# A change to a kernel

A Trainium2 kernel in Tile. Each change is traced through the code before it is run; then its result is given, and at the end why.

## The inputs

From the reference program:

~~~python
D_MODEL = 1024
BATCH = 1
SEQ = 512
DEPTH = 1
HG_HEADS = 8
HG_DK = 128
HG_DV = D_MODEL // HG_HEADS
HG_CHUNK = 64
RET_HEADS = 8
RET_DV = D_MODEL // RET_HEADS
RET_DK = RET_DV // 2
RET_CHUNK = 128
ROPE_BASE = 10000.0
EPS = 1e-6
HG_Q = HG_HEADS * HG_DK
HG_V = HG_HEADS * HG_DV
RET_Q = RET_HEADS * RET_DK
RET_V = RET_HEADS * RET_DV
SPLITS = [HG_Q, HG_Q, HG_V, HG_V, RET_Q, RET_Q, RET_V, RET_V, D_MODEL, D_MODEL]
D_IN = sum(SPLITS)
DEPTH_2 = 2
N_A_LAYERS = DEPTH_2 // 2
N_B_LAYERS = DEPTH_2 - N_A_LAYERS
CONV_WIDTH = 31
HEAD_DIM = 64
N_HEADS = D_MODEL // HEAD_DIM
N_KV_HEADS = N_HEADS // 4
GROUP = N_HEADS // N_KV_HEADS
WINDOW = 128
BLOCK = 128
N_BUCKETS = 32
MAX_DISTANCE = 128
D_FF = -(-8 * D_MODEL // (3 * 256)) * 256
NEG_INF = -1e30
_drawn_inputs = setup_inputs
def setup_inputs(seed=0):
    out = dict(first_inputs(seed))
    for name, value in second_inputs(seed + 1).items():
        if name != "x":
            out[name + "_2"] = value
    return out
def setup_inputs(seed=0):
    import zlib
    import numpy as np
    out = dict(_drawn_inputs(seed))
    spreads = {}
    factors = {'norm_g': 3.268,
     'b_ada': 3.12,
     'hg_lb_logits': 7.003,
     'hg_norm_g': 8.0,
     'ret_norm_g': 8.0,
     'conv_b_pw1_2': 3.627,
     'conv_ln_b_2': 3.868,
     'norm_kv_2': 4.274,
     'sinks_2': 8.0}
    for name, (base, spread) in spreads.items():
        noise = np.random.default_rng([zlib.crc32(name.encode()), seed]).standard_normal(out[name].shape)
        drawn = base * np.exp(spread * noise) if base else spread * noise
        out[name] = __import__('jax').numpy.asarray(drawn.astype(out[name].dtype))
    for name, factor in factors.items():
        out[name] = (out[name] * factor).astype(out[name].dtype)
    return out
~~~

## The kernel

This version passes the check below. Parts that the changes do not touch are left out, as marked.

~~~python
from contextlib import ExitStack
import numpy as np
import concourse.bass as bass
import concourse.tile as tile
from concourse import mybir
from concourse._compat import with_exitstack
F32 = mybir.dt.float32
F32R = mybir.dt.float32r
U8 = mybir.dt.uint8
AF = mybir.ActivationFunctionType
ALU = mybir.AluOpType
AX = mybir.AxisListType
PSUM = bass.MemoryType.PSUM
DRAM = bass.MemoryType.DRAM
P = 128
S = 512
D = 1024
NT = S // P
KD = D // P
EPS = 1e-6
NEG = -1e30
# ... lines 22 to 27 stand in the diff
RET_RATE = 0.6
BKT = 384
def _constants():
    c = {}
    c["ident"] = np.eye(P, dtype=np.float32)
    lv = np.zeros((P, 7, 64), np.float32)
    for i in range(7):
        w = 1 << i
# ... lines 36 to 42 left out
    ang = np.arange(S, dtype=f32)[None, :] * inv[:, None]
# ... lines 44 to 46 left out
    rel = (np.arange(S)[None, :] - np.arange(P)[:, None]).astype(np.float64)
    dec = np.where(rel[:, None, :] >= 0, np.exp(lg[None, :, None] * np.maximum(rel, 0.0)[:, None, :]), 0.0)
    c["decay"] = (0.125 * dec).astype(f32)
# ... lines 50 to 64 left out
def block_kernel(ctx: ExitStack, tc, a, out):
    nc = tc.nc
    sb = ctx.enter_context(tc.tile_pool(name="sb", bufs=1))
    psp = ctx.enter_context(tc.tile_pool(name="psp", bufs=1, space=PSUM))
    drp = ctx.enter_context(tc.tile_pool(name="drp", bufs=1, space=DRAM))
    V, A, G, T = nc.vector, nc.scalar, nc.gpsimd, nc.tensor
    mult, add, sub = ALU.mult, ALU.add, ALU.subtract
    ctx.enter_context(tc.manual_schedule(engines={mybir.EngineType.PE}))
    def const(name, shape, dt=F32):
        return sb.tile(shape, dt, name=name, tag=name)
    def big(name, dt=F32, shape=None):
        return sb.tile(shape or [P, 4096], dt, name=name, tag="big", bufs=7)
# ... lines 77 to 83 stand in the diff
        return psp.tile([P, 512], F32, name=name, tag="mm", bufs=4)
    def aux_ps(name="aux"):
        return psp.tile([P, 512], F32, name=name, tag="aux", bufs=4)
    w_in, w_out = a["w_in"][0], a["w_out"][0]
    w_pw1, w_pw2 = a["conv_w_pw1_2"][0], a["conv_w_pw2_2"][0]
    w_kv, w_q, w_o = a["w_kv_2"], a["w_q_2"][0], a["w_o_2"][0]
    plan = []
    def plan_fm(w, c0):
        plan.append((w, 0, KD, [(c0, P)], None))
    def plan_pair(w, cols, perm):
        for k0 in range(0, KD, 4):
            plan.append((w, k0, 4, cols, perm))
    def plan_tm(w, nk, c0, n=512, k_off=0):
        ch = 1024 // n
        for k0 in range(0, nk, ch):
            plan.append((w, k_off + k0, min(ch, nk - k0), [(c0, n)], None))
    def perm_rot():
        def src(z):
            return lambda t: t.rearrange("p k (h z i) -> p k h z i", h=4, z=2)[:, :, :, z, :]
        def dst(z):
            return lambda t: t.rearrange("p k (z h i) -> p k z h i", h=4, z=2)[:, :, z, :, :]
        return [(src(z), dst(z)) for z in range(2)]
    def perm_q():
        def src(z):
            return lambda t: t.rearrange("p k (z i e) -> p k z i e", z=2, i=2)[:, :, z, :, :]
        def dst(z):
            return lambda t: t.rearrange("p k (i z e) -> p k i z e", z=2, i=2)[:, :, :, z, :]
# ... lines 111 to 121 left out
        for cg in range(2):
            plan_tm(w_in, KD, c0 + cg * 512)
    for cg in range(2):
# ... lines 125 to 128 left out
    for cg in range(2):
        plan_tm(w_pw2, KD, cg * 512)
    def plan_ffn(l):
        base = 0
        for half in FF:
            for m in range(base, base + half):
                plan_fm(a["ffn_w_up_2"][l], m * P)
                plan_fm(a["ffn_w_up_2"][l], DFF + m * P)
            for cg in range(2):
                plan_tm(a["ffn_w_down_2"][l], half, cg * 512, k_off=base)
            base += half
    plan_ffn(0)
    plan_fm(w_kv, 0)
    plan_fm(w_kv, P)
    plan_tm(w_kv, KD, 256, 256)
# ... lines 144 to 146 left out
    for tt in range(2):
        for cg in range(2):
            plan_tm(w_o, 4, cg * 512, k_off=4 * tt)
    plan_ffn(1)
    def load_w(w, k0, nk, cols, perm):
        n = sum(c for _, c in cols)
        w32 = sb.tile([P, nk, n], F32, name="w32", tag="w32", bufs=3)
        wv = w[k0 * P:(k0 + nk) * P, :].rearrange("(k p) n -> p k n", p=P)
        o = 0
        for c0, c in cols:
            nc.sync.dma_start(out=w32[:, :, o:o + c], in_=wv[:, :, c0:c0 + c])
# ... lines 158 to 166 stand in the diff
    taken = [0]
    def take(w, k0, c0):
        i = taken[0]
        taken[0] += 1
        while len(loaded) < min(len(plan), i + 1 + ahead):
            loaded.append(load_w(*plan[len(loaded)]))
        p = plan[i]
        assert p[1] == k0 and p[3][0][0] == c0 and p[0].tensor.name == w.tensor.name and p[0].offset == w.offset, (i, p, k0, c0)
        return loaded[i]
    def mm3(ps, lh, ll, rh, rl, start, stop):
        T.matmul(ps, lhsT=lh, rhs=rh, start=start, stop=False)
        T.matmul(ps, lhsT=lh, rhs=rl, start=False, stop=False)
        T.matmul(ps, lhsT=ll, rhs=rh, start=False, stop=stop)
    def fm_seq(w, tiles, xT, first=0, hook=None):
        xh, xl = xT
        ws, pss = [], []
        for c0, _ in tiles[:first]:
            ws.append(take(w, 0, c0))
            pss.append(mm_ps("fm"))
        for half in range(2):
            for i in range(first):
                hs = slice(half * 256, half * 256 + 256)
                for k in range(KD):
                    mm3(pss[i][:, hs], ws[i][0][:, k, :], ws[i][1][:, k, :], xh[:, k, hs], xl[:, k, hs],
                        k == 0, k == KD - 1)
                if half:
                    tiles[i][1](pss[i])
                if hook:
                    hook(half, i)
                yield
        for c0, evac in tiles[first:]:
            wh, wl = take(w, 0, c0)
            ps = mm_ps("fm")
            for k in range(KD):
                mm3(ps, wh[:, k, :], wl[:, k, :], xh[:, k, :], xl[:, k, :], k == 0, k == KD - 1)
                if k % 2 and k < KD - 1:
                    yield
            evac(ps)
            yield
    def fm_pair(w, c0, xT, evac):
        xh, xl = xT
        ps = [mm_ps(f"pair{m}") for m in range(2)]
# ... lines 209 to 220 left out
    def tm_seq(w, nk, c0, xT, evac, n=512, k_off=0, tail=1, hook=None):
        xh, xl = xT
        ch = 1024 // n
        chunks = [(k0, min(ch, nk - k0)) for k0 in range(0, nk, ch)]
        ps = [mm_ps(f"tm{t}") for t in range(NT)]
        def one(t, k0, k, wt):
            ts = slice(t * P, (t + 1) * P)
            mm3(ps[t][:, :n], xh[:, k0 + k, ts], xl[:, k0 + k, ts], wt[0][:, k, :], wt[1][:, k, :],
                k0 + k == 0, k0 + k == nk - 1)
        for k0, kk in chunks[:-tail]:
            wt = take(w, k_off + k0, c0)
            for k in range(kk):
                for t in range(NT):
                    one(t, k0, k, wt)
                    if t == 1:
                        yield
                yield
        wts = [take(w, k_off + k0, c0) for k0, _ in chunks[-tail:]]
        for t in range(NT):
            for (k0, kk), wt in zip(chunks[-tail:], wts):
                for k in range(kk):
                    one(t, k0, k, wt)
            evac(t, ps[t][:, :n])
            if hook:
                hook(t)
            yield
    side = []
    due = [0.0]
    def step():
        while side:
            try:
                next(side[0])
                return
            except StopIteration:
                side.pop(0)
    def go(gen, rate=0.0):
        for _ in gen:
            due[0] += rate
            while due[0] >= 1.0:
                due[0] -= 1.0
                step()
    def drain():
        while side:
            step()
    def rstd_of(ss, n, scale, name):
        r = small(name, n)
        V.tensor_scalar(out=r, in0=ss, scalar1=scale, scalar2=EPS, op0=mult, op1=add)
        G.tensor_tensor(out=r, in0=r, in1=mhalf[:, :n], op=ALU.pow)
        return r
    def sum_sq(x_t, name, parts=1):
# ... lines 271 to 276 left out
    def new_T(name):
        return big(name + "h", F32R, [P, KD, S]), big(name + "l", F32R, [P, KD, S])
    def transpose_t(src, t, dst):
        h, l = dst
        for q in range(2):
            ps = aux_ps("tr")
            for k in range(4):
                T.transpose(ps[:, k * P:(k + 1) * P], src[:, (4 * q + k) * P:(4 * q + k + 1) * P], ident)
            p3 = ps.rearrange("p (k q) -> p k q", k=4)
            hv, lv = h[:, 4 * q:4 * q + 4, t * P:(t + 1) * P], l[:, 4 * q:4 * q + 4, t * P:(t + 1) * P]
            A.activation(out=hv, in_=p3, func=AF.Copy)
            V.tensor_tensor(out=lv, in0=p3, in1=hv.bitcast(F32), op=sub)
    def transpose_k(src, k, evac):
        ps = aux_ps("tr")
        for t in range(NT):
            T.transpose(ps[:, t * P:(t + 1) * P], src[:, t, k * P:(k + 1) * P], ident)
        evac(k, ps)
    def split_cols(dst, g):
        h, l = dst
        def evac(k, ps):
            A.activation(out=h[:, k, :], in_=ps, func=AF.Copy, scale=g(k))
            V.scalar_tensor_tensor(out=l[:, k, :], in0=ps, scalar=g(k), in1=h[:, k, :].bitcast(F32),
                                   op0=mult, op1=sub)
        return evac
    def split_plain(dst):
        h, l = dst
        def evac(k, ps):
            A.activation(out=h[:, k, :], in_=ps, func=AF.Copy)
# ... lines 305 to 311 stand in the diff
    for t in range(NT):
        nc.sync.dma_start(out=xt[:, t, :], in_=a["x"][0, t * P:(t + 1) * P, :])
    cT = const("cT", [P, 8])
    nc.scalar.dma_start(out=cT, in_=a["c"].rearrange("o (p k) -> p (o k)", k=8))
    ident = const("ident", [P, P])
    nc.scalar.dma_start(out=ident, in_=a["ident"])
    ones = const("ones", [P, P])
    V.memset(ones, 1.0)
    mhalf = const("mhalf", [P, 32])
    V.memset(mhalf, -0.5)
    vecs = {}
    def vectors(part, items, eng):
        n = sum(c for _, _, c in items)
        vrow = scr(f"vrow{part}", (P, P))
        vcol = const(f"vcol{part}", [P, n])
        o = 0
        for name, ap, c in items:
            src = ap.rearrange("l (r q) -> (l r) q", q=P) if len(ap.shape) == 2 else ap.rearrange("(r q) -> r q", q=P)
# ... lines 330 to 341 stand in the diff
    omlb = const("omlb", [P, 8])
    l0, l1 = vecs["lb"][:, 0:8], vecs["lb"][:, 8:16]
    V.tensor_tensor(out=lbm, in0=l0, in1=l1, op=ALU.max)
    V.tensor_tensor(out=lbe[:, 0:8], in0=l0, in1=lbm, op=sub)
    V.tensor_tensor(out=lbe[:, 8:16], in0=l1, in1=lbm, op=sub)
    A.activation(out=lbe, in_=lbe, func=AF.Exp)
    V.tensor_tensor(out=lbm, in0=lbe[:, 0:8], in1=lbe[:, 8:16], op=add)
    V.reciprocal(lbm, lbm)
    V.tensor_tensor(out=lb, in0=lbe[:, 0:8], in1=lbm, op=mult)
    V.tensor_scalar(out=omlb, in0=lb, scalar1=-1.0, scalar2=1.0, op0=mult, op1=add)
    sgc = small("sgc", 8)
    A.activation(out=sgc, in_=cT, func=AF.Sigmoid)
    V.tensor_tensor(out=cT, in0=cT, in1=sgc, op=mult)
# ... lines 355 to 358 left out
    def ada_load(cols):
        w = big("wad", shape=[P, 8, 512])
        n = 512 // len(cols)
        for k0 in range(0, 8, 4):
            for i, c0 in enumerate(cols):
                nc.sync.dma_start(out=w[:, k0:k0 + 4, i * n:(i + 1) * n], in_=wa[:, k0:k0 + 4, c0:c0 + n])
        return w
    def ada_sums(w, name):
        pt = aux_ps("adat")
        for g in range(4):
            T.matmul(pt[g * 32:(g + 1) * 32, :], lhsT=cpad[:, g, :], rhs=w[:, 4 + g, :], start=True, stop=True)
        sv, st = scr(name + "v"), scr(name + "t")
        V.tensor_scalar(out=sv, in0=w[:, 0, :], scalar1=cT[:, 0:1], scalar2=None, op0=mult)
        for k in range(1, 4):
            V.scalar_tensor_tensor(out=sv, in0=w[:, k, :], scalar=cT[:, k:k + 1], in1=sv, op0=mult, op1=add)
        A.activation(out=st, in_=pt, func=AF.Copy)
        return sv, st
    xn = big("xn", shape=[P, NT, D])
    for t in range(NT):
        r = rstd_of(sum_sq(xt[:, t, :], "n1s"), 1, 1.0 / D, "n1r")
        A.activation(out=xn[:, t, :], in_=xt[:, t, :], func=AF.Copy, scale=r[:, 0:1])
    scol = const("scol", [P, 16])
    hT = new_T("hT")
    def evac_h(k, ps):
        t = scr("hs")
        A.activation(out=t, in_=ps, func=AF.Identity, scale=scol[:, 8 + k:9 + k], bias=scol[:, k:k + 1])
        A.activation(out=hT[0][:, k, :], in_=t, func=AF.Copy)
        V.tensor_tensor(out=hT[1][:, k, :], in0=t, in1=hT[0][:, k, :].bitcast(F32), op=sub)
    vh = big("vh", shape=[P, NT, D])
    def evac_v(dst, cg):
# ... lines 389 to 425 stand in the diff
    nc.gpsimd.dma_start(out=lvf, in_=a["lvl"])
    for i in range(7):
        V.tensor_copy(lvl[:, i, :].rearrange("p (o n) -> p o n", o=8),
                      lvf[:, i, :].rearrange("p (o n) -> p o n", o=1).to_broadcast([P, 8, 64]))
    oA = big("oA", shape=[P, NT, D])
    def chain(g, hg):
        ft, kt, qt, at = hg[:, 0, :], hg[:, 1, :], hg[:, 2, :], hg[:, 3, :]
        for j in range(2):
            pa = aux_ps("a0")
            for i in range(4):
                o = j * 512 + i * P
                T.matmul(pa[:, i * P:(i + 1) * P], lhsT=kt[:, o:o + P], rhs=qt[:, o:o + P], start=True, stop=True)
            V.tensor_tensor(out=at[:, j * 512:(j + 1) * 512].rearrange("p (i t) -> p i t", i=4),
                            in0=pa.rearrange("p (i t) -> p i t", i=4),
                            in1=ident.rearrange("p (o t) -> p o t", o=1).to_broadcast([P, 4, P]), op=mult)
        V.tensor_tensor(out=qt, in0=qt, in1=ft, op=mult)
        yield
        tot = ft
        off = {}
        c = 1
        while True:
# ... lines 447 to 478 left out
            if c <= 64:
# ... lines 480 to 485 left out
                tot = nt
# ... lines 487 to 505 left out
    for g in range(4):
        hg = big("hg", shape=[P, 4, 1024])
        def ev_f(j, g=g, hg=hg):
            def ev(ps):
                h = 2 * g + j
                js = slice(j * 512, (j + 1) * 512)
                sg = scr("sgf")
# ... lines 513 to 517 left out
        def ev_q(j, hg=hg):
            def ev(ps):
                sg = scr("sgq")
# ... lines 521 to 528 left out
    qkt = big("qkt", shape=[P, 2, 2, 2, S])
    def rotate(dst):
        got = {}
        def ev(m, ps):
            x1, x2 = scr(f"rx{m}1"), scr(f"rx{m}2")
# ... lines 534 to 538 left out
            r1, r2 = scr("r1"), scr("r2")
            V.tensor_tensor(out=r1, in0=got[0][0], in1=got[1][1], op=sub)
            V.tensor_tensor(out=r2, in0=got[0][1], in1=got[1][0], op=add)
            for hh in range(4):
                for z, r in ((0, r1), (1, r2)):
                    p0 = (hh % 2) * 64 + z * 32
                    nc.sync.dma_start(out=dst[p0:p0 + 32, hh // 2, :], in_=r[hh * 32:(hh + 1) * 32, :])
        return ev
    for ni, base in ((0, 4 * D), (1, 4 * D + 512)):
        for gp in range(2):
            go(fm_pair(w_in, base + gp * 256, hT, rotate(qkt[:, ni, gp])), HG_RATE)
    rv = big("rv", shape=[P, NT, D])
    for cg in range(2):
        go(tm_seq(w_in, KD, 5 * D + cg * 512, hT, evac_v(rv, cg)), HG_RATE)
# ... lines 553 to 562 stand in the diff
            sts[h] = [st[0][:, 0:512], st[1][:, 0:384], st[2][:, 0:256], st[2][:, 256:384]]
            for j in range(4):
                n = 512 - j * P
                pa = aux_ps("rs")
                T.matmul(pa[:, :n], lhsT=kh[:, j * P:(j + 1) * P], rhs=qh[:, j * P:], start=True, stop=True)
                V.tensor_tensor(out=sts[h][j], in0=pa[:, :n], in1=dec[:, :n], op=mult)
        def outputs(h):
            po = aux_ps("ro")
            for t in range(4):
                for s in range(t + 1):
# ... lines 573 to 581 stand in the diff
            outputs(h)
            yield
    def head_norm(o, g_ap, name):
        ss = small(name + "ss", 32)
        for t in range(NT):
            sq = mid("sq")
            A.activation(out=sq, in_=o[:, t, :], func=AF.Square)
            V.tensor_reduce(out=ss[:, t * 8:(t + 1) * 8], in_=sq.rearrange("p (h e) -> p h e", h=8), axis=AX.X, op=add)
        r = rstd_of(ss, 32, 1.0 / P, name + "r")
        gr = bcast_row(name + "g", g_ap)
        for t in range(NT):
            o3 = o[:, t, :].rearrange("p (h e) -> p h e", h=8)
            r3 = r[:, t * 8:(t + 1) * 8].rearrange("p (h e) -> p h e", e=1)
            G.tensor_tensor(out=o3, in0=o3, in1=r3.to_broadcast([P, 8, P]), op=mult)
            G.tensor_tensor(out=o[:, t, :], in0=o[:, t, :], in1=gr, op=mult)
    head_norm(oA, a["hg_norm_g"][0], "hn")
    def ev_gate(o, cg, silu):
        def ev(t, ps):
            sg = scr("gs")
            A.activation(out=sg, in_=ps, func=AF.Sigmoid)
            if silu:
                V.tensor_tensor(out=sg, in0=ps, in1=sg, op=mult)
            ov = o[:, t, cg * 512:(cg + 1) * 512]
            V.tensor_tensor(out=ov, in0=ov, in1=sg, op=mult)
        return ev
    gb = bcast_row("gb", a["b_ada"][0, 2 * D:])
# ... lines 608 to 616 stand in the diff
            js = slice(j * 512, (j + 1) * 512)
            V.tensor_tensor(out=gb[:, js], in0=pg, in1=gb[:, js], op=add)
            yield
    wdT = const("wdT", [P, KD, 4, 8])
# ... lines 621 to 633 stand in the diff
                T.transpose(pw[:, k * 32:(k + 1) * 32], wd[:, (4 * q + k) * P:(4 * q + k + 1) * P], ident[:32, :32])
            for k in range(4):
                V.tensor_copy(wdT[:, 4 * q + k].rearrange("p s b -> p b s"),
                              pw[:, k * 32:(k + 1) * 32].rearrange("p (b s) -> p b s", s=4))
        wds = drp.tile([4, KD, P, 8], F32, name="wds", tag="wds")
        for s in range(4):
            nc.gpsimd.dma_start(out=wds[s].rearrange("i f b -> f i b"), in_=wdT[:, :, s, :])
        for s in range(4):
            nc.gpsimd.dma_start(out=wcol[s * 32:(s + 1) * 32].rearrange("p i (g b) -> p (i g) b", b=8),
                                in_=wds[s].rearrange("i (g f) b -> f (i g) b", f=32))
# ... lines 644 to 652 stand in the diff
        go(tm_seq(w_in, KD, 7 * D + cg * 512, hT, ev_gate(oA, cg, False)), RET_RATE)
    drain()
    head_norm(oB, a["ret_norm_g"][0], "rn")
    for cg in range(2):
        go(tm_seq(w_in, KD, 6 * D + cg * 512, hT, ev_gate(oB, cg, True)))
    x = big("x2", shape=[P, NT, D])
    for t in range(NT):
        nc.sync.dma_start(out=x[:, t, :], in_=a["x"][0, t * P:(t + 1) * P, :])
    mT = new_T("mT")
    def ev_m(cg):
        g = ev_gate(oB, cg, False)
        def ev(t, ps):
            g(t, ps)
            cs_ = slice(cg * 512, (cg + 1) * 512)
            V.tensor_tensor(out=oA[:, t, cs_], in0=oA[:, t, cs_], in1=oB[:, t, cs_], op=add)
        return ev
    def m_transposes(ks):
        for k in ks:
            transpose_k(oA, k, split_plain(mT))
            yield
    go(tm_seq(w_in, KD, 8 * D, hT, ev_m(0)))
    m0 = tm_seq(w_in, KD, 8 * D + 512, hT, ev_m(1))
    next(m0), next(m0)
    side.append(m_transposes(range(4)))
    go(m0, 0.3)
    drain()
    def residual(cg, scale=None):
        def ev(t, ps):
            xv = x[:, t, cg * 512:(cg + 1) * 512]
# ... lines 682 to 688 left out
    def norm_row(x_t, g_row, name, dst=None):
        ss = sum_sq(x_t, name + "s", 2)
        s1 = small(name + "t", 1)
        V.tensor_tensor(out=s1, in0=ss[:, 0:1], in1=ss[:, 1:2], op=add)
        r = rstd_of(s1, 1, 1.0 / D, name + "r")
        d = mid(name) if dst is None else dst
        V.scalar_tensor_tensor(out=d, in0=x_t, scalar=r[:, 0:1], in1=g_row, op0=mult, op1=mult)
        return d
    def last_projection(gens, dst, g_row, pre=None):
# ... lines 698 to 701 left out
        def hook(t):
# ... lines 703 to 705 left out
            if t >= 2:
                transpose_t(xs[t - 2], t - 2, dst)
        go(gens(1, ev, hook))
        def rest(half, i):
            if half == 0 and i < 2:
                transpose_t(xs[2 + i], 2 + i, dst)
        return rest
    fgr = bcast_row("fgr", a["final_g"])
    cvT = new_T("cvT")
    side.append(m_transposes(range(4, 8)))
    wo0 = tm_seq(w_out, KD, 0, mT, residual(0, gb))
    for _ in range(5):
        next(wo0)
    drain()
    go(wo0)
    nmr = bcast_row("nmr", a["norm_mix_2"][0])
    xs = {}
    def wo_hook(t):
        xv = norm_row(x[:, t, :], fgr, "fg", dst=x[:, t, :])
        xs[t] = norm_row(xv, nmr, "nx")
        if t >= 3:
            transpose_t(xs[t - 3], t - 3, cvT)
    go(tm_seq(w_out, KD, 512, mT, residual(1, gb), tail=2, hook=wo_hook))
    transpose_t(xs[1], 1, cvT)
# ... lines 730 to 738 stand in the diff
        G.memset(apad[:, i, :30], 0.0)
        G.memset(apad[:, i, 30 + S:], 0.0)
    taps = []
    def on_vector(i, ap_):
        acc = aux_ps("acc")
        def tap(j):
            w = wdT[:, i, j % 4, j // 4:j // 4 + 1]
            if j == 0:
                V.tensor_scalar(out=acc, in0=ap_[:, 0:S], scalar1=w, scalar2=col("b_dw", i), op0=mult, op1=add)
            else:
                V.scalar_tensor_tensor(out=yc[:, i, :] if j == TAPS - 1 else acc, in0=ap_[:, j:j + S], scalar=w,
                                       in1=acc, op0=mult, op1=add)
        for j in range(TAPS):
            taps.append(lambda j=j: tap(j))
    ptaps = []
    def on_pool(i, ap_):
        def tap(j):
            w = wdT[:, i, j % 4, j // 4:j // 4 + 1]
            if j == 0:
                A.activation(out=yc[:, i, :], in_=ap_[:, 0:S], func=AF.Identity, scale=w, bias=col("b_dw", i))
            else:
                pr = scr("pr")
                A.activation(out=pr, in_=ap_[:, j:j + S], func=AF.Copy, scale=w)
                G.tensor_tensor(out=yc[:, i, :], in0=yc[:, i, :], in1=pr, op=add)
        for j in range(TAPS):
            ptaps.append(lambda j=j: tap(j))
    def on_tensor(i, ap_):
        ad = drp.tile([P, S + 32], F32, name="ad", tag="ad", bufs=2)
        nc.sync.dma_start(out=ad, in_=ap_)
        rt = big("rt", shape=[P, 4, S + 28])
        for s in range(4):
            nc.sync.dma_start(out=rt[s * 32:(s + 1) * 32, :, :],
                              in_=ad[:, s:s + S + 28].rearrange("(g f) u -> f g u", g=4))
        wg = mid("wg", (P, 32, 32))
        G.tensor_tensor(out=wg, in0=m32.rearrange("p (o f) -> p o f", o=1).to_broadcast([P, 32, 32]),
                        in1=wcol[:, i, :].rearrange("p (n o) -> p n o", o=1).to_broadcast([P, 32, 32]), op=mult)
        def products():
            py = aux_ps("py")
            for b in range(8):
                for g in range(4):
# ... lines 779 to 788 stand in the diff
        box = {}
        def ev_a(ps, box=box):
# ... lines 791 to 800 stand in the diff
                on_pool(i, ap_)
            else:
                late.append(on_tensor(i, ap_))
# ... lines 804 to 809 stand in the diff
            n += 1
            for _ in range(2 if n % 4 else 1):
                if taps:
                    taps.pop(0)()
            for _ in range(1):
                if ptaps:
# ... lines 816 to 861 stand in the diff
        wu, wdn = a["ffn_w_up_2"][l], a["ffn_w_down_2"][l]
        base = 0
        for hf, half in enumerate(FF):
            hh = big("hidh", F32R, [P, 8, S])
            hl = big("hidl", F32R, [P, 8, S])
            tl = []
            for i in range(half):
                box = {}
                def ev_g(ps, box=box):
                    sg = scr("fs")
                    A.activation(out=sg, in_=ps, func=AF.Sigmoid)
                    V.tensor_tensor(out=sg, in0=ps, in1=sg, op=mult)
                    box["s"] = sg
                def ev_u(ps, i=i, box=box, hh=hh, hl=hl):
                    hd = scr("hd")
                    V.tensor_tensor(out=hd, in0=ps, in1=box["s"], op=mult)
                    A.activation(out=hh[:, i, :], in_=hd, func=AF.Copy)
                    V.tensor_tensor(out=hl[:, i, :], in0=hd, in1=hh[:, i, :].bitcast(F32), op=sub)
                tl += [((base + i) * P, ev_g), (DFF + (base + i) * P, ev_u)]
            go(fm_seq(wu, tl, fT, first=3 if hf == 0 else 0, hook=first_hook if hf == 0 else None))
            def gens(cg, ev, hook, base=base, half=half, hh=hh, hl=hl, hf=hf):
                return tm_seq(wdn, half, cg * 512, (hh, hl), ev, k_off=base, hook=hook,
                              tail=2 if hf == 2 and cg else 1)
# ... lines 885 to 889 left out
            base += half
    fT0 = new_T("fT0")
    rest0 = last_projection(lambda cg, ev, hook: tm_seq(w_pw2, KD, cg * 512, sT, ev, hook=hook, tail=2 if cg else 1),
                            fT0, bcast_row("nf0", a["norm_ffn_2"][0]))
# ... lines 894 to 896 left out
    def bias_rows():
        oh = scr("oh", (32, BKT))
        nc.gpsimd.dma_start(out=oh, in_=a["onehot"])
        ng = scr("ng", (16, BKT))
# ... lines 901 to 903 left out
        nc.gpsimd.dma_start(out=snk, in_=bass.AP(tensor=sap.tensor, offset=sap.offset, ap=[[0, P], [1, 16]]))
        pb = aux_ps("pb")
        T.matmul(pb[:16, :BKT], lhsT=rb, rhs=oh, start=True, stop=True)
        V.tensor_tensor(out=ng, in0=pb[:16, :BKT], in1=ng, op=add)
        nc.gpsimd.dma_start(out=brow, in_=ng.rearrange("h (o v) -> h o v", o=1).to_broadcast([16, P, BKT]))
    an = [None] * NT
    def last_ffn0(gens):
        bias_rows()
        go(gens(0, residual(0), None))
        def hook(t):
# ... lines 914 to 941 stand in the diff
    qTb = big("qTb", shape=[P, 4, 2, S])
    def q_proj(tt):
        for ip in range(2):
            def ev(m, ps, ip=ip):
                A.activation(out=qTb[:, tt * 2 + ip, m, :], in_=ps, func=AF.Copy)
            yield from fm_pair(w_q, tt * 512 + ip * 128, aT, ev)
    groups = [(kv, n) for kv in range(4) for n in range(NT)]
    live, scs = {}, {}
    def att_a(i):
# ... lines 951 to 955 left out
        sc = mid("sc", (P, 4, 256))
        scs[i] = sc
        for hp in range(2):
            pa = aux_ps("sc")
            for m in range(2):
                T.matmul(pa[:, m * nk:(m + 1) * nk], lhsT=qTb[rows, tt * 2 + hp, m, n * P:(n + 1) * P],
                         rhs=kT[rows, tt, (n - 1) * P + k0:(n + 1) * P], start=True, stop=True)
            V.scalar_tensor_tensor(out=sc[:, 2 * hp:2 * hp + 2, k0:],
                                   in0=pa[:, :2 * nk].rearrange("p (m k) -> p m k", m=2), scalar=0.125,
                                   in1=bias[:, kv * 4 + 2 * hp:kv * 4 + 2 * hp + 2, k0:], op0=mult, op1=add)
        m4, es, sm = small("m4", 4), small("es", 4), small("sm", 4)
        sk = snk[:, kv * 4:kv * 4 + 4]
        V.tensor_reduce(out=m4, in_=sc[:, :, k0:], axis=AX.X, op=ALU.max)
        V.tensor_tensor(out=m4, in0=m4, in1=sk, op=ALU.max)
        V.tensor_tensor(out=es, in0=sk, in1=m4, op=sub)
        V.tensor_scalar(out=m4, in0=m4, scalar1=-1.0, scalar2=None, op0=mult)
        A.activation(out=es, in_=es, func=AF.Exp)
# ... lines 973 to 975 left out
        V.tensor_tensor(out=sm, in0=sm, in1=es, op=add)
# ... lines 977 to 996 left out
        live[i] = pT
# ... lines 998 to 1009 left out
        A.activation(out=oh, in_=p3, func=AF.Copy)
        V.tensor_tensor(out=ol, in0=p3, in1=oh.bitcast(F32), op=sub)
# ... lines 1012 to 1028 left out
    def wo_part(tt, cg, ev, hook=None, tail=1):
        return tm_seq(w_o, 4, cg * 512, (oT[0][:, 4 * tt:], oT[1][:, 4 * tt:]), ev, k_off=4 * tt, hook=hook, tail=tail)
    for _ in range(7):
        step()
    for cg in range(2):
        go(wo_part(0, cg, residual(cg)), 0.75)
    drain()
# ... lines 1036 to 1039 left out
    def last_ffn1(gens):
        go(gens(0, residual(0), None))
        def hook(t):
# ... lines 1043 to 1067 left out
~~~

## The check

Each version is built for the chip and then run in the instruction-level simulator with its race detector on. The run must end, and the outputs must be finite and agree with the reference within bounds. A version can fail by a data race, a semaphore race, a deadlock, NaN or inf, wrong values, a read of memory that it has not written, or a refusal by the build. The simulator fills memory that was never written with NaN and refuses most reads of bytes that still belong to an earlier tile. Tile gives a tile its slot at its first write; tiles of one tag take their slots in the order in which the code first writes them, while other ready work may be reordered; a deadlock over slots is found when the kernel is built.

## Change 1, to the kernel above

~~~diff
--- before.py
+++ after.py
@@ -22,6 +22,7 @@
 DFF = 2816
 KF = DFF // P
 TAPS = 31
+AHEAD = 300
 ON_VECTOR = (1, 2, 4)
 ON_POOL = (0, 3)
 HG_RATE = 0.5
@@ -77,7 +78,7 @@
     def scr(name, shape=(P, 512), dt=F32):
         return sb.tile(list(shape), dt, name=name, tag="scr", bufs=7)
     def mid(name, shape=(P, 1024), dt=F32):
-        return sb.tile(list(shape), dt, name=name, tag="mid", bufs=7)
+        return sb.tile(list(shape), dt, name=name, tag="mid", bufs=6)
     def small(name, n, dt=F32):
         return sb.tile([P, n], dt, name=name, tag="small", bufs=24)
     def mm_ps(name="mm"):
@@ -158,9 +159,10 @@
             o += c
         hi = sb.tile([P, nk, n], F32R, name="whi", tag="whi", bufs=3)
         lo = sb.tile([P, nk, n], F32R, name="wlo", tag="wlo", bufs=3)
-        for src, dst in perm or [(lambda t: t, lambda t: t)]:
-            A.activation(out=dst(hi), in_=src(w32), func=AF.Copy)
-            V.tensor_tensor(out=dst(lo), in0=src(w32), in1=dst(hi).bitcast(F32), op=sub)
+        with tc.high_priority(offset=AHEAD):
+            for src, dst in perm or [(lambda t: t, lambda t: t)]:
+                A.activation(out=dst(hi), in_=src(w32), func=AF.Copy)
+                V.tensor_tensor(out=dst(lo), in0=src(w32), in1=dst(hi).bitcast(F32), op=sub)
         return hi, lo
     ahead = 2
     loaded = []
@@ -305,7 +307,7 @@
             V.tensor_tensor(out=l[:, k, :], in0=ps, in1=h[:, k, :].bitcast(F32), op=sub)
         return evac
     def bcast_row(name, ap, n=D):
-        t = sb.tile([P, n], F32, name=name, tag="row", bufs=2)
+        t = sb.tile([P, n], F32, name=name, tag="row", bufs=3)
         nc.sync.dma_start(out=t, in_=bass.AP(tensor=ap.tensor, offset=ap.offset, ap=[[0, P], [1, n]]))
         return t
     xt = big("xt", shape=[P, NT, D])
@@ -330,12 +332,14 @@
             eng.dma_start(out=vrow[o:o + c], in_=src)
             vecs[name] = vcol[:, o:o + c]
             o += c
-        pv = aux_ps("pv")
-        T.transpose(pv[:, :n], vrow[:n], ident[:n, :n])
-        V.tensor_copy(vcol, pv[:, :n])
+        def finish():
+            pv = aux_ps("pv")
+            T.transpose(pv[:, :n], vrow[:n], ident[:n, :n])
+            V.tensor_copy(vcol, pv[:, :n])
+        return finish
     def col(name, i=0):
         return vecs[name][:, i:i + 1]
-    vectors(0, [("norm_g", a["norm_g"], 8), ("b_ada", a["b_ada"], 24), ("lb", a["hg_lb_logits"], 16)], nc.scalar)
+    vectors(0, [("norm_g", a["norm_g"], 8), ("b_ada", a["b_ada"], 24), ("lb", a["hg_lb_logits"], 16)], nc.scalar)()
     lbm = const("lbm", [P, 8])
     lb = const("lb", [P, 8])
     lbe = const("lbe", [P, 16])
@@ -389,37 +393,34 @@
         def ev(t, ps):
             A.activation(out=dst[:, t, cg * 512:(cg + 1) * 512], in_=ps, func=AF.Copy)
         return ev
-    def modulation():
-        ws = {}
-        for fp in range(KD // 2):
-            ws[fp] = ada_load((fp * 256, D + fp * 256))
-            if fp == 0:
-                continue
-        for fp in range(KD // 2):
-            parts = ada_sums(ws[fp], "ada")
-            yield
-            ps = aux_ps("adap")
-            for j in range(4):
-                for i, part in enumerate(parts):
-                    T.matmul(ps[:, j:j + 1], lhsT=part[:, j * P:(j + 1) * P], rhs=ones[:, 0:1],
-                             start=(i == 0), stop=(i == 1))
-            o = 2 * fp
-            sh, gm, ba = scol[:, o:o + 2], scol[:, 8 + o:10 + o], vecs["b_ada"]
-            V.tensor_tensor(out=sh, in0=ps[:, 0:2], in1=ba[:, o:o + 2], op=add)
-            V.scalar_tensor_tensor(out=gm, in0=ps[:, 2:4], scalar=1.0, in1=ba[:, o + 8:o + 10], op0=add, op1=add)
-            V.tensor_tensor(out=gm, in0=gm, in1=vecs["norm_g"][:, o:o + 2], op=mult)
-            for k in (o, o + 1):
-                transpose_k(xn, k, evac_h)
-            yield
-    side.append(modulation())
-    step(), step(), step()
+    def ada_columns(fp, parts):
+        ps = aux_ps("adap")
+        for j in range(4):
+            for i, part in enumerate(parts):
+                T.matmul(ps[:, j:j + 1], lhsT=part[:, j * P:(j + 1) * P], rhs=ones[:, 0:1],
+                         start=(i == 0), stop=(i == 1))
+        o = 2 * fp
+        sh, gm, ba = scol[:, o:o + 2], scol[:, 8 + o:10 + o], vecs["b_ada"]
+        V.tensor_tensor(out=sh, in0=ps[:, 0:2], in1=ba[:, o:o + 2], op=add)
+        V.scalar_tensor_tensor(out=gm, in0=ps[:, 2:4], scalar=1.0, in1=ba[:, o + 8:o + 10], op0=add, op1=add)
+        V.tensor_tensor(out=gm, in0=gm, in1=vecs["norm_g"][:, o:o + 2], op=mult)
+        for k in (o, o + 1):
+            transpose_k(xn, k, evac_h)
+    NF = KD // 2
+    wads = [ada_load((fp * 256, D + fp * 256)) for fp in range(NF)]
+    parts = [ada_sums(wads[0], "ada")]
+    ada_columns(0, parts[0])
+    parts.append(ada_sums(wads[1], "ada"))
     v0 = tm_seq(w_in, KD, 2 * D, hT, evac_v(vh, 0))
-    for i in range(3):
-        step()
-        for _ in range(4):
-            next(v0)
-    drain()
-    go(v0)
+    for fp in range(NF):
+        if fp < NF - 1:
+            for _ in range(4):
+                next(v0)
+            ada_columns(fp + 1, parts[fp + 1])
+            if fp + 2 < NF:
+                parts.append(ada_sums(wads[fp + 2], "ada"))
+        else:
+            go(v0)
     go(tm_seq(w_in, KD, 2 * D + 512, hT, evac_v(vh, 1)))
     lvl = mid("lvl", (P, 7, 512), U8)
     lvf = scr("lvf", (P, 7, 64))
@@ -553,10 +554,12 @@
     drain()
     oB = big("oB", shape=[P, NT, D])
     def retention():
-        sts = {}
+        sts, decs = {}, {}
+        def table(hp):
+            decs[hp] = mid("dec", (P, 2, 512))
+            nc.gpsimd.dma_start(out=decs[hp], in_=a["decay"][:, 2 * hp:2 * hp + 2, :])
         def scores(h):
-            dec = scr("dec")
-            nc.gpsimd.dma_start(out=dec, in_=a["decay"][:, h, :])
+            dec = decs[h // 2][:, h % 2, :]
             qh = qkt[(h % 2) * 64:(h % 2) * 64 + 64, 0, h // 4, (h % 4) // 2, :]
             kh = qkt[(h % 2) * 64:(h % 2) * 64 + 64, 1, h // 4, (h % 4) // 2, :]
             st = [scr(f"st{i}") for i in range(3)]
@@ -573,9 +576,13 @@
                     T.matmul(po[:, t * P:(t + 1) * P], lhsT=sts[h][s][:, (t - s) * P:(t - s + 1) * P],
                              rhs=rv[:, s, h * P:(h + 1) * P], start=(s == 0), stop=(s == t))
             A.activation(out=oB[:, :, h * P:(h + 1) * P], in_=po.rearrange("p (t e) -> p t e", t=4), func=AF.Copy)
+        table(0), table(1)
+        yield
         scores(0)
         yield
         for h in range(8):
+            if h % 2 and h < 5:
+                table(h // 2 + 2)
             if h < 7:
                 scores(h + 1)
                 yield
@@ -608,9 +615,11 @@
     def gate_mod():
         for j in range(2):
             w = ada_load((2 * D + j * 512,))
-            yield
+            for _ in range(8):
+                yield
             parts = ada_sums(w, "adg")
-            yield
+            for _ in range(4):
+                yield
             pg = aux_ps("pg")
             for i, part in enumerate(parts):
                 T.matmul(pg, lhsT=ones, rhs=part, start=(i == 0), stop=(i == 1))
@@ -621,13 +630,15 @@
     wcol = const("wcol", [P, KD, 32])
     m32 = const("m32", [P, 32])
     def small_weights():
-        vectors(1, [("norm_mix", a["norm_mix_2"], 16), ("norm_ffn", a["norm_ffn_2"], 16),
+        fin = vectors(1, [("norm_mix", a["norm_mix_2"], 16), ("norm_ffn", a["norm_ffn_2"], 16),
                     ("b_pw1", a["conv_b_pw1_2"], 16), ("b_dw", a["conv_b_dw_2"], 8), ("ln_g", a["conv_ln_g_2"], 8),
                     ("ln_b", a["conv_ln_b_2"], 8), ("norm_kv", a["norm_kv_2"], 8)], nc.gpsimd)
         wd = mid("wd", (32, D))
         V.memset(wd, 0.0)
         nc.gpsimd.dma_start(out=wd[:TAPS], in_=a["conv_w_dw_2"][0])
-        yield
+        for _ in range(16):
+            yield
+        fin()
         for q in range(2):
             pw = aux_ps("pw")
             for k in range(4):
@@ -644,9 +655,14 @@
         for s in range(4):
             G.tensor_copy(m32[s * 32:(s + 1) * 32], ident[s * 32:(s + 1) * 32, s * 32:(s + 1) * 32])
         yield
-    side.append(retention())
-    side.append(gate_mod())
-    side.append(small_weights())
+    def both(*gens):
+        gens = list(gens)
+        while gens:
+            for g in list(gens):
+                if next(g, g) is g:
+                    gens.remove(g)
+            yield
+    side.append(both(retention(), gate_mod(), small_weights()))
     for cg in range(2):
         go(tm_seq(w_in, KD, 3 * D + cg * 512, hT, ev_gate(oA, cg, True)), RET_RATE)
     for cg in range(2):
@@ -730,9 +746,6 @@
     def rest_cv(half, i):
         if half == 0 and i < 2:
             transpose_t(xs[2 + i], 2 + i, cvT)
-    bp2 = bcast_row("bp2", a["conv_b_pw2_2"][0])
-    for t in range(NT):
-        G.tensor_tensor(out=x[:, t, :], in0=x[:, t, :], in1=bp2, op=add)
     yc = big("yc", shape=[P, KD, S])
     apad = big("apad", shape=[P, 7, S + 32])
     for i in range(7):
@@ -779,10 +792,7 @@
                     T.matmul(py[g * 32:(g + 1) * 32, :], lhsT=wg[:, g * 8 + b, :], rhs=rt[:, g, 4 * b:4 * b + S],
                              start=(b == 0), stop=(b == 7))
             A.activation(out=yc[:, i, :], in_=py, func=AF.Identity, bias=col("b_dw", i))
-            finished(i)
         return products
-    def finished(i):
-        pass
     tiles = []
     late = []
     for i in range(KD):
@@ -791,10 +801,11 @@
             box["a"] = ps
         def ev_g(ps, i=i, box=box):
             sg = scr("gl")
-            A.activation(out=sg, in_=ps, func=AF.Sigmoid, bias=col("b_pw1", 8 + i))
             ap_ = apad[:, i % 7, :]
-            V.scalar_tensor_tensor(out=ap_[:, 30:30 + S], in0=box["a"], scalar=col("b_pw1", i), in1=sg,
-                                   op0=add, op1=mult)
+            with tc.high_priority(offset=AHEAD):
+                A.activation(out=sg, in_=ps, func=AF.Sigmoid, bias=col("b_pw1", 8 + i))
+                V.scalar_tensor_tensor(out=ap_[:, 30:30 + S], in0=box["a"], scalar=col("b_pw1", i), in1=sg,
+                                       op0=add, op1=mult)
             if i in ON_VECTOR:
                 on_vector(i, ap_)
             elif i in ON_POOL:
@@ -804,6 +815,11 @@
                 if len(late) > 1:
                     late.pop(0)()
         tiles += [(i * P, ev_a), (D + i * P, ev_g)]
+    bp2 = bcast_row("bp2", a["conv_b_pw2_2"][0])
+    for t in range(NT):
+        for cg in range(2):
+            xv = x[:, t, cg * 512:(cg + 1) * 512]
+            G.tensor_tensor(out=xv, in0=xv, in1=bp2[:, cg * 512:(cg + 1) * 512], op=add)
     def conv_main():
         n = 0
         for _ in fm_seq(w_pw1, tiles, cvT, first=2, hook=rest_cv):
@@ -816,46 +832,58 @@
                     ptaps.pop(0)()
             yield
     go(conv_main())
+    def stats(i):
+        y = yc[:, i, :]
+        V.tensor_tensor(out=y, in0=y, in1=shift, op=sub)
+        sq = scr("lsq")
+        A.activation(out=sq, in_=y, func=AF.Square)
+        for q, src in enumerate((y, sq)):
+            for t in range(NT):
+                o = (q * NT + t) * KD + i
+                T.matmul(pc[:, o:o + 1], lhsT=src[:, t * P:(t + 1) * P], rhs=ones[:, 0:1], start=True, stop=True)
+    pm = aux_ps("pm")
+    for j, i in enumerate((0, 1)):
+        T.matmul(pm, lhsT=ones, rhs=yc[:, i, :], start=(j == 0), stop=(j == 1))
+    shift = mid("shift", (P, S))
+    V.tensor_scalar(out=shift, in0=pm, scalar1=1.0 / 256, scalar2=None, op0=mult)
+    pc = aux_ps("pc")
+    for i in (0, 1, 2, 5):
+        stats(i)
     while taps or ptaps:
         if taps:
             taps.pop(0)()
         if ptaps:
             ptaps.pop(0)()
-    for f in late:
-        f()
-    pm = aux_ps("pm")
-    for k in range(KD):
-        T.matmul(pm, lhsT=ones, rhs=yc[:, k, :], start=(k == 0), stop=(k == KD - 1))
-    mean = scr("mean")
-    V.tensor_scalar(out=mean, in0=pm, scalar1=1.0 / D, scalar2=None, op0=mult)
-    for k in range(KD):
-        V.tensor_tensor(out=yc[:, k, :], in0=yc[:, k, :], in1=mean, op=sub)
-    pvv = aux_ps("pvv")
-    for k in range(KD):
-        sq = scr("lsq")
-        A.activation(out=sq, in_=yc[:, k, :], func=AF.Square)
-        T.matmul(pvv, lhsT=ones, rhs=sq, start=(k == 0), stop=(k == KD - 1))
-    var = scr("var")
-    V.tensor_scalar(out=var, in0=pvv, scalar1=1.0 / D, scalar2=EPS, op0=mult, op1=add)
-    vdg = scr("vdg")
+    late.pop(0)()
+    assert not late
+    for i in (4, 3, 6, 7):
+        stats(i)
+    tot = small("tot", 8)
+    V.tensor_reduce(out=tot, in_=pc[:, :8 * KD].rearrange("p (q k) -> p q k", k=KD), axis=AX.X, op=add)
+    V.tensor_scalar(out=tot, in0=tot, scalar1=1.0 / D, scalar2=None, op0=mult)
+    vr = small("vr", 8)
+    V.tensor_tensor(out=vr[:, 0:4], in0=tot[:, 0:4], in1=tot[:, 0:4], op=mult)
+    V.scalar_tensor_tensor(out=vr[:, 0:4], in0=tot[:, 4:8], scalar=EPS, in1=vr[:, 0:4], op0=add, op1=sub)
+    G.tensor_tensor(out=vr[:, 0:4], in0=vr[:, 0:4], in1=mhalf[:, :4], op=ALU.pow)
+    V.tensor_tensor(out=vr[:, 4:8], in0=vr[:, 0:4], in1=tot[:, 0:4], op=mult)
     id4 = ident.rearrange("p (o t) -> p o t", o=1).to_broadcast([P, NT, P])
-    V.tensor_tensor(out=vdg.rearrange("p (i t) -> p i t", i=NT), in0=var.rearrange("p (i t) -> p i t", i=NT),
-                    in1=id4, op=mult)
-    vc = small("vc", NT)
-    V.tensor_reduce(out=vc, in_=vdg.rearrange("p (i t) -> p i t", i=NT), axis=AX.X, op=add)
-    G.tensor_tensor(out=vc, in0=vc, in1=mhalf[:, :NT], op=ALU.pow)
-    V.tensor_tensor(out=vdg.rearrange("p (i t) -> p i t", i=NT), in0=id4,
-                    in1=vc.rearrange("p (i o) -> p i o", o=1).to_broadcast([P, NT, P]), op=mult)
-    prs = aux_ps("prs")
-    T.matmul(prs, lhsT=ones, rhs=vdg, start=True, stop=True)
+    pln = []
+    for q in range(2):
+        dg = scr(f"dg{q}")
+        V.tensor_tensor(out=dg.rearrange("p (i t) -> p i t", i=NT), in0=id4,
+                        in1=vr[:, 4 * q:4 * q + 4].rearrange("p (i o) -> p i o", o=1).to_broadcast([P, NT, P]), op=mult)
+        pb = aux_ps(f"pln{q}")
+        T.matmul(pb, lhsT=ones, rhs=dg, start=True, stop=True)
+        pln.append(pb)
     sT = new_T("sT")
     for k in range(KD):
         z = scr("z")
-        V.tensor_tensor(out=z, in0=yc[:, k, :], in1=prs, op=mult)
-        V.tensor_scalar(out=z, in0=z, scalar1=col("ln_g", k), scalar2=col("ln_b", k), op0=mult, op1=add)
+        V.tensor_tensor(out=z, in0=yc[:, k, :], in1=pln[0], op=mult)
+        V.tensor_tensor(out=z, in0=z, in1=pln[1], op=sub)
         sg = scr("zs")
-        A.activation(out=sg, in_=z, func=AF.Sigmoid)
-        V.tensor_tensor(out=z, in0=z, in1=sg, op=mult)
+        A.activation(out=sg, in_=z, func=AF.Sigmoid, scale=col("ln_g", k), bias=col("ln_b", k))
+        A.activation(out=z, in_=z, func=AF.Identity, scale=col("ln_g", k), bias=col("ln_b", k))
+        (V if k == 0 else G).tensor_tensor(out=z, in0=z, in1=sg, op=mult)
         A.activation(out=sT[0][:, k, :], in_=z, func=AF.Copy)
         V.tensor_tensor(out=sT[1][:, k, :], in0=z, in1=sT[0][:, k, :].bitcast(F32), op=sub)
     def ffn(l, fT, first_hook, last):
@@ -914,28 +942,43 @@
             ss = sum_sq(x[:, t, :], "ans", 2)
             s1 = small("ant", 1)
             V.tensor_tensor(out=s1, in0=ss[:, 0:1], in1=ss[:, 1:2], op=add)
-            r = rstd_of(s1, 1, 1.0 / D, "anr")
+            rs[t] = rstd_of(s1, 1, 1.0 / D, "anr")
             an[t] = mid("an")
-            A.activation(out=an[t], in_=x[:, t, :], func=AF.Copy, scale=r[:, 0:1])
+            V.scalar_tensor_tensor(out=an[t], in0=x[:, t, :], scalar=rs[t][:, 0:1], in1=gkv, op0=mult, op1=mult)
+            if t >= 2:
+                transpose_t(an[t - 2], t - 2, kvT)
         go(gens(1, residual(1), hook))
+    rs = {}
+    kvT = new_T("kvT")
+    gkv = bcast_row("gkv", a["norm_kv_2"])
     ffn(0, fT0, rest0, last_ffn0)
-    kvT, aT = new_T("kvT"), new_T("aT")
-    ev_kv = split_cols(kvT, lambda k: col("norm_kv", k))
-    ev_aq = split_cols(aT, lambda k: col("norm_mix", 8 + k))
-    for k in range(KD):
-        ps = aux_ps("tr")
+    aT = new_T("aT")
+    gaq = bcast_row("gaq", a["norm_mix_2"][1])
+    def rest_kv(half, i):
+        if half == 0 and i < 2:
+            transpose_t(an[2 + i], 2 + i, kvT)
+    def q_norm(t):
+        d = mid("aq")
+        V.scalar_tensor_tensor(out=d, in0=x[:, t, :], scalar=rs[t][:, 0:1], in1=gaq, op0=mult, op1=mult)
+        return d
+    def q_transposes():
+        d = q_norm(0)
         for t in range(NT):
-            T.transpose(ps[:, t * P:(t + 1) * P], an[t][:, k * P:(k + 1) * P], ident)
-        ev_kv(k, ps)
-        ev_aq(k, ps)
+            yield
+            dn = q_norm(t + 1) if t + 1 < NT else None
+            yield
+            transpose_t(d, t, aT)
+            d = dn
     kT = mid("kT", (P, 2, S))
     vv = mid("vv", (P, NT, 256))
     def ev_k(m):
         return lambda ps: A.activation(out=kT[:, m, :], in_=ps, func=AF.Copy)
     def ev_vv(t, ps):
         A.activation(out=vv[:, t, :], in_=ps, func=AF.Copy)
-    go(fm_seq(w_kv, [(0, ev_k(0)), (P, ev_k(1))], kvT))
-    go(tm_seq(w_kv, KD, 256, kvT, ev_vv, n=256))
+    go(fm_seq(w_kv, [(0, ev_k(0)), (P, ev_k(1))], kvT, first=2, hook=rest_kv))
+    side.append(q_transposes())
+    go(tm_seq(w_kv, KD, 256, kvT, ev_vv, n=256), 0.7)
+    drain()
     bias = big("bias", shape=[P, 16, 256])
     nc.sync.dma_start(out=bias, in_=bass.AP(tensor=brow.tensor, offset=brow.offset + 127,
                                             ap=[[BKT - 1, P], [P * BKT, 16], [1, 256]]))
~~~

### Trace

1. The hunks in order.
   - `AHEAD = 300` is added.
   - `mid` goes from 7 to 6 slots and `row` from 2 to 3.
   - The `hi`/`lo` split in `load_w` is put under high priority.
   - `vectors` returns `finish`.
   - The `modulation` generator becomes straight code around `v0`.
   - The decay table moves from `scr` to a `mid` tile per head pair.
   - `gate_mod` and `small_weights` get more yields and run beside `retention` through `both`.
   - The `bp2` add moves after the tile list and is cut into halves.
   - `finished` is removed, and the gate evacuation gets high priority.
   - The convolution layer norm is rewritten with `shift`, `pc` and `pln`.
   - `kvT` and `aT` are now built by token through `gkv` and `gaq` rows.

2. Space. `mid` loses one slot of 1024 fp32, 4096 bytes, and `row` gains one of D fp32, 4096 bytes. The new `mid` tiles fit: `dec` (2x512) is 4096 bytes, `shift` is 2048 and `aq` is 4096. No `const` is added, so the total does not move.

3. Modulation. Does `v0` read `hT` columns before they exist? With n=512, `ch` is 2. Three chunks yield four times each, so four `next(v0)` calls issue exactly one chunk, k = 2fp and 2fp+1.
   - fp=0 uses k 0,1, written by `ada_columns(0, ...)`, and then issues columns 1.
   - fp=2 uses k 4,5 and then issues columns 3.
   - fp=3 runs `go(v0)` for k 6,7.
   - `parts` grows to index 3 at fp=1, before its use at fp=2.
   - `big`: xt, xn, four wad and hTh make 7. hTl takes the slot of xt, which is finished once `xn` is written, and `vh` takes that of wads[0].

4. `both`: steps by hand.
   - Step 1: tables 0 and 1, the first `wad`, `vrow1` and `wd`.
   - Step 2: scores(0). Step 3: scores(1). Step 4: outputs(0). Step 5: table(2) and scores(2). Step 9: table(3) and scores(4).
   - Table 2 serves heads 4 and 5 and table 3 heads 6 and 7, so every `decs[h // 2]` is set before its read.
   - Step 17 has outputs(7) and `fin()`. All 80 rows of `vrow` that the transpose takes are loaded, and `col(...)` of these vectors is read only later.

5. Does `scr` with 7 slots lock up, now that `vrow1` lives from step 1 to 17? At step 9 the live tiles are vrow, three of st(3) and three of st(4): 7. Then `ada_sums` asks for two more, and a gate `gs` queues behind. PE is in program order, so the question is whether PE blocks before outputs(3).
   - The `pt` matmuls need only `aux`, and outputs(3) follows at step 10 and needs neither waiting tile.
   - Rate 0.6 puts step 9 at yield 15 and step 10 at yield 17. Between them PE starts only t = 0,1 of the next `tm_seq`, whose `mm` slots come from evacuations 0 and 1, already served.
   - outputs(3) then frees three slots.

6. Step 11: live are vrow, st(4) and the two parts, 6. st(5)[0] gets the seventh slot; the other two wait. `pa` for j=1..3 keep three `aux` banks, and the one of j=0 is released. outputs(4) at step 12 takes that fourth bank, reads st(4) and frees three slots. Step 13 repeats this with scores(6): `pg` takes the fourth bank, reads both parts and frees two slots, and the waiting st tiles go on. At step 15, vrow plus six is 7. It is tight, but no PE instruction waits on a later one.

7. Other pools in that phase. `big`: hT (2), oA, qkt, rv, wad and oB are 7; the second `wad` at step 14 follows the last read of the first. `mid`: four dec tiles and `wd` are 5 of 6.

8. Layer norm: are yc 0, 1, 2 and 5 complete at `for i in (0, 1, 2, 5)`? `fm_seq` with `first=2` yields 4 + 14x4 = 60 times.
   - Pool taps: channel 0 starts at n=4 and ends at n=34; channel 3 gets n=35..60, 26 of 31.
   - Vector taps: channel 1 starts at n=12 and ends at n=29. Channel 2 ends at n=47, and channel 4 has 23 of 31 at n=60.
   - `late`: at i=6 channel 5 is popped, at i=7 channel 6, so one is left. `late.pop(0)()` empties it and the assert holds.
   - The `while taps or ptaps` loop finishes 4 and 3 before `for i in (4, 3, 6, 7)`. No unwritten row is read.

9. PSUM there: acc of channel 4, `pm` and `pc`, then `py`, against 4 `aux` slots; `pm` ends with `shift`. In `pc`, o = (q*4+t)*8+i covers 0..63, each column written once with `start=True`. The Trainium skill's PSUM page says that such a start clears written-bits and not data, so earlier columns keep their sums.

10. The arithmetic. Subtracting one per-token `shift` from all channels leaves the normalised value alone. `tot[0:4]` is the mean and `tot[4:8]` the mean square; vr = ms + EPS - mean², then its power -0.5. `dg` is a diagonal, and a matmul by ones spreads vr[t] over all partitions. z = y*rstd - mean*rstd, one PSUM operand per Vector instruction. The pool multiplies touch only `z` and `sg`, both SBUF. The affine by ln_g and ln_b comes in both Sigmoid and Identity.

11. kv path. `gkv` is written before `ffn(0, ...)`. At the hook, x, hh, hl and kvT occupy 5 `big` slots, with at most fT0 beside them, 7. Tokens 0 and 1 are transposed in the hook at t=2,3. `rest_kv` does 2 and 3 in half 0, ahead of half 1, which reads columns 256 on. `rs` holds 4 of 24 small slots. `q_transposes` reads `x` before the attention residual, and `drain()` ends it before `q_proj`. The take order, two fm tiles and then the tm chunks, matches the plan.

12. `row`: gb, fgr and nmr are 3; bp2 follows the last use of gb. `mid` at `wo_hook`: four xs fit in 6. The attention lines that use `mid` are partly left out, so that count cannot be completed.

13. Weighing: every place traced closes. The riskiest new access is the `scr` demand of `ada_sums` beside `retention`, closed by `outputs(h)` finding a free `aux` bank. What remains is the unprinted attention use of six `mid` slots. The forecast is a pass.

Verdict before the run: it passes the check (chance of passing: 77 in 100).

### Result

The version passed the check.

## Why change 1 passed

A near version deadlocked:

~~~text
DeadlockException: Deadlock detected!
Tile nmr_4061 (needed by I-4062, InstDMACopy from kernel.py::311) is waiting for a slot of tag 'row' of pool 'sb' (bufs=3); all of that tag's slots are held by fgr_3893, gb_2407, rng_3288.
Tile st0_2738 (needed by I-2743, InstTensorTensor from kernel.py::571) is waiting for a slot of tag 'scr' of pool 'sb' (bufs=6); all of that tag's slots are held by adgt_2692, adgv_2691, st0_2671, st1_2672, st2_2673, vrow1_2441.
[cut]
~~~

From that version to this one:

~~~diff
--- before.py
+++ after.py
@@ -77,7 +77,7 @@
         return sb.tile(shape or [P, 4096], dt, name=name, tag="big", bufs=7)
     def scr(name, shape=(P, 512), dt=F32):
-        return sb.tile(list(shape), dt, name=name, tag="scr", bufs=6)
+        return sb.tile(list(shape), dt, name=name, tag="scr", bufs=7)
     def mid(name, shape=(P, 1024), dt=F32):
-        return sb.tile(list(shape), dt, name=name, tag="mid", bufs=7)
+        return sb.tile(list(shape), dt, name=name, tag="mid", bufs=6)
     def small(name, n, dt=F32):
         return sb.tile([P, n], dt, name=name, tag="small", bufs=24)
~~~

The tightest point is step 11 of `both`. `vrow1`, the three `st` tiles of head 4 and the two tiles from `ada_sums` hold six `scr` slots when `scores(5)` starts. With `bufs=7` its first tile takes the seventh. The multiply for j=0 then runs and frees one `pa` bank of the four `aux` slots; `po` of `outputs(4)` takes it, reads head 4's tiles and frees three slots.

The near version has `bufs=6`. Its message lists exactly that set as holders: `adgt_2692, adgv_2691, st0_2671, st1_2672, st2_2673, vrow1_2441`, with `st0_2738` waiting. The heads behind the ids are inferred, but step 11 is where the printed yields give this set. No multiply of the new head can then run, so its four `pa` tiles likely keep every `aux` slot. `po` cannot start, and the `pg` matmuls that would free the two parts come later on the hand-ordered PE. The message cuts off before any `aux` line. The `row` wait on `nmr_4061` likely follows from the same stall.

The deciding rule is Tile's slot rule in the message: a tile waits until a slot of its tag is released. The near version's extra `mid` slot does not help.

On a chip. No chip run of this version is shown, and a pass in the simulator leaves that open.

The trace in hindsight. The forecast was right. Step 6 decided it: six tiles live at step 11, a seventh slot for `st(5)[0]`, and the freed bank for `outputs(4)`. The near run supports that count by failing with one slot fewer.

Step 5 does not agree with itself: by its own numbers "PE starts only t = 0,1 of the next `tm_seq`" is false, since yield 15 follows t=2 and t=3 of the first `tm_seq` would also run before yield 17. Its yield 15 also assumes exact sums and a `due` that starts at zero. Added up from zero in floating point, `due` stays just below 1.0 at yield 15, so step 9 comes at yield 16, after t=3, and step 10 at yield 17. The start value rests on lines left out before this phase.

Step 12 left the attention count in `mid` open because of left-out lines; the pass settles that six slots suffice in the build.

To carry over. When generators are interleaved over one slot tag, list the tiles live at each joint step and check that the oldest consumer can still get its PSUM slot while the newest producer waits for an SBUF slot.
